# A change to a kernel

A Trainium2 kernel in raw Bass. Each change is traced through the code before it is run; then its result is given, and at the end why.

## The inputs

From the reference program:

~~~python
D_MODEL = 1024
BATCH = 1
SEQ = 256
DEPTH = 2
DEC_BATCH = 8
DEC_SEQ = 4
PAST_LEN = 1024
PAGE_SIZE = 128
HEAD_DIM = 64
ROT_DIM = HEAD_DIM // 4
ROPE_THETA = 500000.0
EPS = 1e-6
BLK = 128
NEG = -1e30
H_A = 8
Q_LORA = 384
KV_LORA = 256
NOPE_A = 64
ROPE_A = 32
V_A = 64
MLA_SCALE = (NOPE_A + ROPE_A) ** -0.5
H_B = 8
DIL_PATTERNS = ((128, 1), (512, 4), (2048, 16))
B_WINDOW = 2048
H_C = 16
KV_C = 4
C_WINDOW = 128
F_DENSE = 2816
N_EXPERTS = 8
TOP_K = 2
F_EXPERT = 3584
N_AB = (DEPTH + 1) // 2
N_C = DEPTH // 2
OFF_KV = Q_LORA
OFF_KR = Q_LORA + KV_LORA
OFF_B = Q_LORA + KV_LORA + ROPE_A
D_IN_AB = OFF_B + 3 * H_B * HEAD_DIM
D_CAT_AB = H_A * V_A + H_B * HEAD_DIM
D_QKV_C = (H_C + 2 * KV_C) * HEAD_DIM
kernel_name = 'hybrid_mla_dilated_swa_sink_moe_step'
F32 = jnp.float32
~~~

The reference program's inputs, by name, type and shape:

~~~text
x_prompt: float32 [1, 256, 1024]
x_sample: float32 [8, 4, 1024]
c_prompt: float32 [1, 1024]
c_sample: float32 [8, 1024]
cache_mla_ckv: float32 [1, 80, 128, 256]
cache_mla_krope: float32 [1, 80, 128, 32]
cache_b_k: float32 [1, 8, 1024, 8, 64]
cache_b_v: float32 [1, 8, 1024, 8, 64]
cache_c_k: float32 [1, 8, 128, 4, 64]
cache_c_v: float32 [1, 8, 128, 4, 64]
page_table: int32 [8, 8]
w_ada: float32 [2, 1024, 6144]
b_ada: float32 [2, 6144]
g_pre_mix: float32 [2, 1024]
g_post_mix: float32 [2, 1024]
g_pre_ffn: float32 [2, 1024]
g_post_ffn: float32 [2, 1024]
w_in_ab: float32 [1, 1024, 2208]
g_q_a: float32 [1, 384]
w_q_b: float32 [1, 384, 768]
g_kv_a: float32 [1, 256]
w_kv_b: float32 [1, 256, 8, 128]
w_out_ab: float32 [1, 1024, 1024]
w_ffd_in: float32 [1, 1024, 5632]
w_ffd_out: float32 [1, 2816, 1024]
w_qkv_c: float32 [1, 1024, 1536]
sinks_c: float32 [1, 16]
w_out_c: float32 [1, 1024, 1024]
w_router: float32 [1, 1024, 8]
b_router: float32 [1, 8]
w_moe_in: float32 [1, 8, 1024, 7168]
w_moe_out: float32 [1, 8, 3584, 1024]
~~~

## The kernel

This version passes the check below. Parts that the changes do not touch are left out, as marked.

~~~python
from contextlib import ExitStack
import numpy as np
import concourse.bass as bass
from concourse import mybir
F32 = mybir.dt.float32
I32 = mybir.dt.int32
U32 = mybir.dt.uint32
ALU = mybir.AluOpType
ACT = mybir.ActivationFunctionType
AX_X = mybir.AxisListType.X
D, P, KD = 1024, 128, 8
NTP, NB, TS = 256, 8, 4
NS = NB * TS
NT = NTP + NS
# ... lines 15 to 19 left out
FD, NE, FE = 2816, 8, 3584
NFD, NFE = FD // P, FE // P
# ... lines 22 to 24 left out
NA1 = 12
MLA_SCALE = float(NOPE + RA) ** -0.5
# ... lines 27 to 40 stand in the diff
C_EPS = C_CM + 128
NCST = C_EPS + 1
M_A, M_B, M_C, M_SB, M_NA, M_NB = 0, 384, 768, 1152, 1152 + BCOLS, 1152 + BCOLS + 256
NMSK = M_NB + 256
def shape_constants():
    f = np.float32
    c = np.zeros((P, NCST), f)
# ... lines 48 to 54 stand in the diff
    for half, at in ((RA // 2, C_RA), (HD // 8, C_RB)):
        inv = f(THETA) ** (-np.arange(half, dtype=f) / f(half))
        for t in range(3):
            ang = pos[t].astype(f)[:, None] * inv.astype(f)[None, :]
            cos, sin = np.cos(ang).astype(f), np.sin(ang).astype(f)
# ... lines 60 to 82 left out
def ring_plan():
    plan = [("ada0", j, 1) for j in range(12)]
# ... lines 85 to 103 left out
    at, arrived, total = {}, {}, [0] * NSLOT
    for n, (kind, j, dmas) in enumerate(plan):
        total[n % NSLOT] += 16 * dmas
        at[(kind, j)] = n
# ... lines 108 to 114 left out
def ada1_steps():
    u0 = units_of_layer0()
    at = [u for u in range(-1, len(u0) - 1) if u0[u + 1][0] in ("As", "Bs")]
    return {u: j for j, u in enumerate(at[:NA1])}
def units_of_layer1():
    out = []
    for i in range(8):
        out += [("Cs", i), ("Cp", 2 * i), ("Cp", 2 * i + 1)]
# ... lines 123 to 129 stand in the diff
    NU = len(units)
    rows_of = {"Ap": 128, "Bp": 128, "Cp": 128, "As": 32, "Bs": 32, "Cs": 64}
    ktiles_of = {"As": NPG, "Bs": 5, "Cs": 1}
    ctx = ExitStack()
    with ctx:
        def sb(name, shape, dt=F32):
# ... lines 136 to 143 stand in the diff
        o_or_q = sb("o_or_q", [P, KD * NT])
        rinv_rstd = sb("rinv_rstd", [P, 2 * NT])
        rinv, rstd = rinv_rstd[:, 0:NT], rinv_rstd[:, NT:2 * NT]
        mod = sb("mod", [P, 2, 48, 9])
        coef = sb("coef", [P, 4, KD, 9])
        cst = sb("cst", [P, NCST])
# ... lines 150 to 164 left out
        fT = work[:, 2304:4608].rearrange("p (k n) -> p k n", k=KD)
# ... lines 166 to 204 left out
                [gqkv[0:CB * NT_ADA, 0:WA], rinv_rstd[0:CB * NT_ADA, 0:WA]]]
        probsT = mixview(768).rearrange("p (b n) -> p b n", b=2)
# ... lines 207 to 224 stand in the diff
        topf = rt[:, 72:78].rearrange("p (t n) -> p t n", t=3)
        gate = rt[:, 84:96].rearrange("p (t n) -> p t n", t=3)
        oh = rt[:, 96:144].rearrange("p (w t n) -> p w t n", w=2, t=3)
        mask = rt[:, 144:168].rearrange("p (t n) -> p t n", t=3)
        gates = rt[:, 168:195].rearrange("p (n t) -> p n t", t=3)
        posm = rt[:, 195:222].rearrange("p (n t) -> p n t", t=3)
        cur = rt[:, 222:228].rearrange("p (w t) -> p w t", w=2)
        pm_t = rt[:, 232:256].rearrange("p (t n) -> p t n", t=3)
        cnt = rt[:, 256:264]
        passes = rt[:, 265:266]
        passes_i = rt[:, 267:268].bitcast(I32)
        silu_d = z[:, 22 * NT:23 * NT]
        ps = ctx.enter_context(nc.psum_tensor("ps", [P, 8 * 512], F32))
        def bank(i, n=512, at_=0, rows=P):
# ... lines 239 to 245 stand in the diff
        s_pt = sem("page_table_loaded")
        x_tp, x_cp = sem("x_transposed"), sem("x_copied")
        c_silu, c_tp, c_cp = sem("c_silu"), sem("c_transposed"), sem("c_copied")
        sq_done, sq_added, stat_done, std_done = sem("squares_done"), sem("squares_added"), sem("sums_done"), sem("std_done")
        h_part, h_done, x_upd = sem("h_before_shift"), sem("h_done"), sem("x_updated")
        ada_done, ada_row, ada_tp, ada_add = sem("ada_done"), sem("ada_rows_copied"), sem("ada_transposed"), sem("ada_added")
        z_done, z_cp, z_rdy = sem("z_done"), sem("z_copied"), sem("z_ready")
        t_done, t_cpA, t_cpV = (sem("mixer_transposes_done"), sem("mixer_transposes_copied_act"),
                               sem("mixer_transposes_copied_vec"))
        q_done, q_cp, q_rope = sem("q_done"), sem("q_copied"), sem("q_roped")
        qn_rdy = sem("qn_ready")
        bd_rdy = sem("block_diagonal_ready")
        kt_tp = [sem("cache_transposed_even"), sem("cache_transposed_odd")]
        kt_cp = [sem("cache_copied_even"), sem("cache_copied_odd")]
        sc_done, sc_cp, mx_done, ex_done, pr_done = (sem("scores_done"), sem("scores_copied"), sem("max_done"),
                                                     sem("exp_done"), sem("probs_done"))
        pt_tp, pt_cp, pv_done, pv_cp = (sem("probs_transposed"), sem("probsT_copied"), sem("pv_done"),
                                        sem("pv_copied"))
        ob_done, ob_cp = sem("b_rows_done"), sem("b_rows_copied")
        oa_done, oa_cp = sem("oa_done"), [sem("oa_copied_act"), sem("oa_copied_vec")]
        f_done, f_cp = sem("f_done"), sem("f_copied")
        gu_done, si_done, act_done = sem("gate_up_done"), sem("silu_done"), sem("act_done")
        y_tp, y_cp, s_out = sem("y_transposed"), sem("y_copied"), sem("stored")
        s_out0 = sem("stored_layer0")
        s_out1 = sem("stored_layer1")
        chain_v = sem("vector_chain")
# ... lines 272 to 280 stand in the diff
        chain_e = sem("vector_chain_experts")
        KT_BANKS = (7, 6, 2)
# ... lines 283 to 303 left out
        def t_copies(engine, copy, act, t0, t1):
            for t in range(t0, t1):
                if by_act(t) == act:
                    dst, r0, r1, n = t_dst[t]
                    engine.wait_ge(t_done, t + 1)
                    copy(dst, ps[r0:r1, 512 * (4 + t % 4):512 * (4 + t % 4) + n]).then_inc(t_cpA if act else t_cpV, 1)
# ... lines 310 to 325 left out
        for kind, j, _n in plan:
# ... lines 327 to 339 left out
        def _(sp):
# ... lines 341 to 361 left out
            def put(kind, j):
# ... lines 363 to 365 left out
                if kind == "in_ab":
                    c0, w = ((0, 384), (384, 288), (672, 512), (1184, 512), (1696, 512))[j]
# ... lines 368 to 375 left out
                elif kind in ("bk", "bv"):
                    src = t_in["cache_b_k" if kind == "bk" else "cache_b_v"][0, j].rearrange("s h d -> s (h d)")
# ... lines 378 to 380 left out
                elif kind == "mla":
                    ck, kr = t_in["cache_mla_ckv"][0], t_in["cache_mla_krope"][0]
                    with sp.Fori(0, NPG) as i:
                        page = sp.value_load(ptab[0:1, bass.ds(NPG * j + i, 1)], min_val=0, max_val=ck.shape[0] - 1)
                        sp.dma_start(ring[:, n % NSLOT, bass.ds(256 * i, 256)],
                                     ck[bass.ds(page, 1), :, :].rearrange("a s c -> (a s) c")).then_inc(s, 16)
                        sp.dma_start(ring[:, n % NSLOT, bass.ds(2048 + 64 + 96 * i, 32)],
                                     kr[bass.ds(page, 1), :, :].rearrange("a s c -> (a s) c")).then_inc(s, 16)
# ... lines 389 to 413 left out
            sp.wait_ge(s_pt, 16)
            for kind, j, _n in plan[12:]:
# ... lines 416 to 454 stand in the diff
            gp.dma_start(gqkv[:, 0:QL], t_in["g_q_a"].broadcast_to([P, QL])).then_inc(s_ld, 16)
            gp.dma_start(gqkv[:, QL:QL + KV], t_in["g_kv_a"].broadcast_to([P, KV])).then_inc(s_ld, 16)
            gp.dma_start(sinks[:, :], t_in["sinks_c"].broadcast_to([P, HC])).then_inc(s_ld, 16)
            gp.dma_start(brout[:, :], t_in["b_router"].broadcast_to([P, NE])).then_inc(s_ld, 16)
# ... lines 459 to 463 left out
            def store(dst, src, s):
                gp.dma_start(dst, src).then_inc(s, 16)
# ... lines 466 to 481 left out
            for kk in range(2):
                cols = slice(512 * kk, 512 * kk + 512)
                gp.wait_ge(y_cp, 3 * kk + 3)
# ... lines 485 to 491 left out
        def _(pe):
            mm, tp = nc.tensor.matmul, nc.tensor.transpose
# ... lines 494 to 852 left out
            for j in range(3):
                landed("qkv_c", j)
                wt = chunk("qkv_c", j, 0, 4096).rearrange("p (k m) -> p k m", k=KD)
                for t, (t0, n) in enumerate(TILES):
                    if nz >= 19:
                        pe.wait_ge(z_cp, nz - 3)
                    for k in range(KD):
                        if nz == 15:
                            pe.wait_ge(h_done, 16 + k + 1)
# ... lines 862 to 868 stand in the diff
            pe.wait_ge(z_rdy, 11)
            for k in range(2):
                tp_tiles(lambda t, n: z_c[0:n, t, 1024 + 128 * k:1152 + 128 * k], 128)
            copied(pe, nt - 1)
# ... lines 873 to 882 stand in the diff
                for k in range(KD):
                    if t == 0:
                        pe.wait_ge(h_done, 24 + k + 1)
                    last = mm(bank(0, 8, 8 * t, n), hT[:, k, t0:t0 + n], wrout[:, k, :], start=(k == 0), stop=(k == KD - 1))
# ... lines 887 to 896 left out
            for t in range(3):
                for tt in range(t + 1):
                    last = mm(bank(1, 8, 8 * t), cst[:, C_UP:C_UP + 128] if tt == t else ones, mask[:, tt, :],
                              start=(tt == 0), stop=(tt == t))
# ... lines 901 to 991 stand in the diff
            npass = pe.value_load(passes_i[0:1, :], min_val=1, max_val=MAXPASS)
            with pe.If(npass > 1):
                with pe.Fori(1, npass) as p_:
# ... lines 995 to 1001 stand in the diff
                pe.wait_ge(x_upd, 24 + 4 * kk + 4)
                for t, (t0, n) in enumerate(TILES):
                    for k in range(4):
                        last = tp(bank(3 * kk + t, 128, 128 * k, n), xT[:, 4 * kk + k, t0:t0 + n], ident)
                    last.then_inc(y_tp, 1)
        @block.scalar
        def _(act):
            def fn(out, in_, f, **kw):
                return nc.scalar.activation(out, in_, f, **kw)
            def fn_copy(out, in_):
                return fn(out, in_, ACT.Copy)
            def std(n):
                act.wait_ge(stat_done, n + 1)
                fn(rstd[:, :], bank(7, NT), ACT.Sqrt, scale=1.0 / D, bias=cst[:, C_EPS:C_EPS + 1]).then_inc(std_done, 1)
# ... lines 1016 to 1019 left out
            def f_out(L, n):
                for k in range(KD):
                    act.wait_ge(f_done, 8 * L + k + 1)
                    fn(sq[:, k, :], bank(4 + k % 2, NT), ACT.Square).then_inc(sq_done, 1)
                    fn(fT[:, k, :], bank(4 + k % 2, NT), ACT.Copy).then_inc(f_cp, 1)
# ... lines 1025 to 1031 left out
            fn(cstok, ctok, ACT.Silu).then_inc(c_silu, 1)
# ... lines 1033 to 1116 left out
            def unit_out(u):
# ... lines 1118 to 1132 left out
                elif kind == "Bs":
                    for r in range(2):
                        for j in range(4):
                            c0 = 512 * (3 + u % 2) + 32 * j + 4 * (2 * j + r)
                            last = fn(oT[64 * r:64 * r + 64, 4 + j, tok:tok + TS], ps[64 * r:64 * r + 64, c0:c0 + 4], ACT.Copy)
                else:
                    for r in range(2):
                        for j in range(2):
                            c0 = 512 * out_bank(u) + 64 * j + 16 * (2 * j + r)
# ... lines 1142 to 1182 left out
            for h in range(0, HA, 2):
                act.wait_ge(oa_done, h + 1)
                fn(oT[0:64, h // 2, :], ps[0:64, 512 * (h % 4):512 * (h % 4) + NT], ACT.Copy).then_inc(oa_cp[0], 1)
# ... lines 1186 to 1188 left out
            for f in range(NFD):
# ... lines 1190 to 1192 left out
                fn(silu_d, bank(2 * (f % 2), NT), ACT.Silu).then_inc(si_done, 1)
# ... lines 1194 to 1196 left out
            for j in range(3):
                for t, (t0, n) in enumerate(TILES):
                    act.wait_ge(z_done, nz + 1)
                    out, src = z_c[0:n, t, 512 * j:512 * j + 512], bank(nz % 4, 512, 0, n)
                    if j < 2:
                        out = out.rearrange("p (r a d) -> p a r d", a=2, r=4)
                        src = src.rearrange("p (a r d) -> p a r d", a=2, r=4)
                    fn(out, src, ACT.Copy).then_inc(z_cp, 1)
# ... lines 1205 to 1211 left out
            for t, (t0, n) in enumerate(TILES):
                for kk in range(2):
                    i = 2 * t + kk
                    act.wait_ge(htok_tp, i + 1)
                    fn(htok[t][0:n, 512 * kk:512 * kk + 512], bank(4 + i % 2, 512, 0, n), ACT.Copy).then_inc(htok_cp, 1)
            act.wait_ge(lg_cp, 1)
# ... lines 1218 to 1250 stand in the diff
            npass = act.value_load(passes_i[0:1, :], min_val=1, max_val=MAXPASS)
# ... lines 1252 to 1258 stand in the diff
            std(7)
            for i in range(6):
                kk, t = i // 3, i % 3
                n = TILES[t][1]
                act.wait_ge(y_tp, i + 1)
                fn(htok[t][0:n, 512 * kk:512 * kk + 512], bank(i, 512, 0, n), ACT.Copy).then_inc(y_cp, 1)
        @block.vector
        def _(dve):
# ... lines 1267 to 1276 left out
            def pre_norm(n, l, w):
# ... lines 1278 to 1286 left out
                V.tensor_tensor(sample(hT), sample(hT), per_batch(sh), ALU.add).then_inc(h_part, 1)
                for k in range(KD):
                    V.scalar_tensor_tensor(out=hT[:, k, 0:NTP], in0=xT[:, k, 0:NTP], scalar=coef[:, 2 * w, k, 0:1],
                                           in1=rinv[:, 0:NTP], op0=ALU.mult, op1=ALU.mult).then_inc(h_part, 1)
# ... lines 1291 to 1301 left out
            def post_norm(n, m, w):
# ... lines 1303 to 1316 left out
                base = nv[0]
# ... lines 1318 to 1328 left out
            def coefficients(l):
                for w in range(2):
                    for i, (name, blk) in enumerate((("pre", 8), ("post", 16))):
                        g = vecT[:, 96 + 32 * w + 16 * i + 8 * l:96 + 32 * w + 16 * i + 8 * l + 8].unsqueeze(2).broadcast_to([P, 8, 9])
                        src = mod[:, l, 24 * w + blk:24 * w + blk + 8, :]
# ... lines 1334 to 1429 left out
            def unit_max(u):
# ... lines 1431 to 1441 left out
                scale = MLA_SCALE if kind[0] == "A" else HD_SCALE
# ... lines 1443 to 1524 left out
            for h in range(1, HA, 2):
                dve.wait_ge(oa_done, h + 1)
                V.tensor_copy(oT[64:128, h // 2, :], ps[64:128, 512 * (h % 4):512 * (h % 4) + NT]).then_inc(oa_cp[1], 1)
            post_norm(1, 0, 0)
            pre_norm(2, 0, 1)
            for f in range(NFD):
                dve.wait_ge(si_done, f + 1)
                V.tensor_tensor(actd[:, f, :], bank(2 * (f % 2) + 1, NT), silu_d, ALU.mult).then_inc(act_done, 1)
# ... lines 1533 to 1555 left out
            V.memset(oh, 0.0)
            V.memset(gate, 0.0)
# ... lines 1558 to 1564 stand in the diff
                last = V.tensor_tensor(logit[0:n, t, :], bank(0, 8, 8 * t, n), brout[0:n, :], ALU.add)
            link(last)
            for t, (t0, n) in enumerate(TILES):
# ... lines 1568 to 1581 left out
            V.tensor_tensor(mask, oh[:, 0, :, :], oh[:, 1, :, :], ALU.add).then_inc(msk_done, 1)
# ... lines 1583 to 1603 left out
            ne = [0]
            def elink(ins, base):
                ne[0] += 1
                ins.then_inc(chain_e, 1)
                dve.wait_ge(chain_e, base + ne[0])
            def choose(e, gathered, turned, base):
                if gathered is not None:
                    dve.wait_ge(e_gat, gathered)
                    dve.wait_ge(e_ptp, turned)
                V.tensor_copy(cur[:, 0:1, :], posm[:, bass.ds(e, 1), :])
                elink(V.tensor_copy(cur[:, 1:2, :], gates[:, bass.ds(e, 1), :]), base)
                for t in range(3):
                    last = V.tensor_scalar(pick[:, t, :], iota_c, cur[:, 0, t:t + 1], None, ALU.is_equal)
# ... lines 1617 to 1644 stand in the diff
            pass_body(0, 0, 1)
            dve.wait_ge(pass_rdy, 1)
            npass = dve.value_load(passes_i[0:1, :], min_val=1, max_val=MAXPASS)
            with dve.If(npass > 1):
                with dve.Fori(1, npass) as p_:
                    dve.wait_ge(e_pick, 9 * p_)
                    ne[0] = 0
                    base = 10 * p_ - 1
# ... lines 1653 to 1659 stand in the diff
_INS = ["x_prompt", "x_sample", "c_prompt", "c_sample", "cache_mla_ckv", "cache_mla_krope", "cache_b_k", "cache_b_v",
        "cache_c_k", "cache_c_v", "page_table", "w_ada", "b_ada", "g_pre_mix", "g_post_mix", "g_pre_ffn", "g_post_ffn",
# ... lines 1662 to 1670 left out
def kernel(**inputs):
# ... lines 1672 to 1675 left out
    cst, msk = shape_constants()
    for name, a in [(n, inputs[n]) for n in _INS] + [("cst", cst), ("msk", msk)]:
        a = np.ascontiguousarray(a)
        arrays[f"in_{name}"] = a
        t_in[name] = nc.dram_tensor(f"in_{name}", a.shape, mybir.dt.from_np(a.dtype), kind="ExternalInput").ap()
# ... lines 1681 to 1685 left out
~~~

## The check

Each version is built for the chip and then run in the instruction-level simulator with its race detector on. The run must end, and the outputs must be finite and agree with the reference within bounds. A version can fail by a data race, a semaphore race, a deadlock, NaN or inf, wrong values, a read of memory that it has not written, or a refusal by the build. The simulator fills memory that was never written with NaN and refuses most reads of bytes that still belong to an earlier tile.

## Change 1, to the kernel above

~~~diff
--- before.py
+++ after.py
@@ -27,14 +27,18 @@
 HD_SCALE = float(HD) ** -0.5
 EPS, NEG = 1e-6, -1e30
 THETA = 500000.0
-CAP = 144
+NARROW, EXTRA = 64, 32
+CAP = P + EXTRA
 MAXPASS = -(-NT // CAP)
-CX = CAP - P
+PICK = CAP + 2 * P
+FCH = FE // 512
 SLOT = 4096
 NSLOT = 4
-OSLOT = 14 * 256
+NMSLOT = 7
+MIX = 14336
+TAIL = NMSLOT * SLOT
 BCOLS = 5 * 128
-C_ID, C_ONE, C_UP, C_IC, C_I8 = 0, 128, 256, 384, 384 + CAP
+C_ID, C_ONE, C_UP, C_IC, C_I8 = 0, 128, 256, 384, 384 + PICK
 C_RA = C_I8 + 8
 C_RB = C_RA + 3 * 64
 C_CM = C_RB + 3 * 32
@@ -48,7 +52,7 @@
     c[:, C_ID:C_ID + 128] = np.eye(P)
     c[:, C_ONE:C_ONE + 128] = 1
     c[:, C_UP:C_UP + 128] = np.triu(np.ones((P, P)), 1)
-    c[:, C_IC:C_IC + CAP] = np.arange(CAP)
+    c[:, C_IC:C_IC + PICK] = np.concatenate([np.arange(CAP), np.arange(P) % NARROW, P + np.arange(P) % EXTRA])
     c[:, C_I8:C_I8 + 8] = np.arange(8)
     c[:, C_EPS] = EPS
     pos = [np.arange(128), 128 + np.arange(128), PAST + np.arange(128) % TS]
@@ -123,7 +127,8 @@
     return out
 def build(nc, t_in, t_out):
     plan, at, arrived, ring_total = ring_plan()
-    NPLAN = len(plan)
+    def slot_at(kind, j):
+        return at[(kind, j)] % NSLOT
     ada1 = ada1_steps()
     units = units_of_layer0() + units_of_layer1()
     NU0 = len(units_of_layer0())
@@ -136,8 +141,9 @@
             return ctx.enter_context(nc.sbuf_tensor(name, shape, dt))
         def sem(name):
             return ctx.enter_context(nc.semaphore(name))
-        ring = sb("ring", [P, NSLOT, SLOT])
-        mix = sb("mix", [P, 4 * OSLOT])
+        big = sb("big", [P, NSLOT * SLOT + MIX])
+        ring = big[:, 0:NSLOT * SLOT].rearrange("p (s n) -> p s n", s=NSLOT)
+        mix = big[:, NSLOT * SLOT:NSLOT * SLOT + MIX]
         xT = sb("xT", [P, KD, NT])
         work = sb("work", [P, 3 * KD * NT])
         z = sb("z", [P, 6624])
@@ -207,18 +213,27 @@
         qbd = mixview(1024)
         qbd0 = qbd.rearrange("p (b j n) -> p b j n", b=NB, j=4)
         qbd1 = qbd.rearrange("p (b j n) -> p b j n", b=NB, j=2)
-        oring = mix[:, 0:4 * OSLOT].rearrange("p (s n) -> p s n", s=4)
-        acte = z[:, 0:28 * CAP].rearrange("p (f n) -> p f n", f=28)
-        hsel = z[:, 28 * CAP:36 * CAP].rearrange("p (k n) -> p k n", k=KD)
-        oeT = z[:, 36 * CAP:44 * CAP].rearrange("p (k n) -> p k n", k=KD)
-        sil = z[:, 44 * CAP:46 * CAP].rearrange("p (b n) -> p b n", b=2)
-        otok = [work[:, 0:D], work[0:CX, D:2 * D]]
+        slots = (slot_at("qkv_c", 2), slot_at("c_cache", 0), 4, 5, 6, slot_at("out_c", 0), slot_at("out_c", 1))
+        def wslot(c):
+            n = slots[c % NMSLOT]
+            return big[:, n * SLOT:n * SLOT + SLOT]
+        actT = [z[:, 0:FCH * 256].rearrange("p (j n) -> p j n", j=FCH),
+                z[:, FCH * 256:FCH * 512].rearrange("p (j n) -> p j n", j=FCH),
+                z[:, FCH * 512:FCH * 640].rearrange("p (j n) -> p j n", j=FCH)]
+        hsel = z[:, FCH * 640:FCH * 640 + KD * CAP].rearrange("p (k n) -> p k n", k=KD)
+        a_at = FCH * 640 + KD * CAP
+        a_tok = [z[:, a_at:a_at + 256], z[:, a_at + 256:a_at + 512], z[:, a_at + 512:a_at + 640]]
+        tail = big[:, TAIL:NSLOT * SLOT + MIX]
+        sil = [tail[:, 0:256], tail[:, 256:512], tail[:, 512:640]]
+        putT = [tail[:, 640:640 + NT], tail[:, 640 + NT:640 + 2 * NT]]
+        rt = tail[:, 640 + 2 * NT:2048]
+        otok = [work[:, 0:512], work[:, 512:1024], work[:, 1024:1280]]
         gpl = work[:, 2 * D:2 * D + 2]
         cnt_i = work[0:1, 2 * D + 8:2 * D + 16].bitcast(I32)
         htok = [work[:, 4608:4608 + D], work[:, 4608 + D:4608 + 2 * D], o_or_q[:, 0:D]]
-        pick = o_or_q[:, D:D + 3 * CAP].rearrange("p (t n) -> p t n", t=3)
-        putT = [o_or_q[:, D + 3 * CAP:D + 3 * CAP + NT], o_or_q[0:CX, D + 3 * CAP + NT:D + 3 * CAP + 2 * NT]]
-        rt = o_or_q[:, D + 3 * CAP + 2 * NT:2304]
+        pick = o_or_q[:, D:D + 3 * PICK].rearrange("p (t n) -> p t n", t=3)
+        E_BANK = ((0, 1, 2), (3, 1, 2))
+        G_BANK = (0, 1, 3)
         logit = rt[:, 0:24].rearrange("p (t n) -> p t n", t=3)
         top = rt[:, 24:48].rearrange("p (t n) -> p t n", t=3)
         topi = rt[:, 48:72].bitcast(U32).rearrange("p (t n) -> p t n", t=3)
@@ -239,7 +254,7 @@
             return ps[0:rows, 512 * i + at_:512 * i + at_ + n]
         ident = cst[:, C_ID:C_ID + 128]
         ones = cst[:, C_ONE:C_ONE + 128]
-        iota_c = cst[:, C_IC:C_IC + CAP]
+        iota_c = cst[:, C_IC:C_IC + PICK]
         s_in = [sem(f"ring_in{i}") for i in range(NSLOT)]
         s_ld, s_ldm = sem("loaded"), sem("loaded_vectors")
         s_xload = sem("x_loaded")
@@ -272,9 +287,10 @@
         htok_tp, htok_cp, lg_done, lg_cp = sem("htok_transposed"), sem("htok_copied"), sem("logits_done"), sem("logits_copied")
         ge_done, msk_done, pos_done, pass_rdy = sem("gate_exp_done"), sem("route_masks_done"), sem("positions_done"), sem("passes_ready")
         e_gu, e_si, e_act = sem("e_gate_up_done"), sem("e_silu_done"), sem("e_act_done")
-        e_in, e_used = [sem(f"oring_in{i}") for i in range(4)], sem("oring_used")
-        e_half, e_ocp = sem("e_out_first_half_done"), sem("e_out_copied")
-        e_tp, e_tcpA, e_tcpV = sem("e_out_transposed"), sem("e_out_tok_copied_act"), sem("e_out_tok_copied_vec")
+        e_in = [sem(f"expert_weights_in{i}") for i in range(NMSLOT)]
+        e_g, e_o = sem("e_gate_weights_used"), sem("e_out_weights_used")
+        e_t, e_tcA, e_tcV = sem("e_act_turned"), sem("e_act_turned_copied_act"), sem("e_act_turned_copied_vec")
+        e_ocA, e_ocV = sem("e_out_copied_act"), sem("e_out_copied_vec")
         e_cb, e_add = sem("combine_done"), sem("combine_added")
         e_pick, e_gat, e_gcpA, e_gcpV = sem("pick_ready"), sem("gathered"), sem("gather_copied_act"), sem("gather_copied_vec")
         e_ptp, e_pcp = sem("put_transposed"), sem("put_copied")
@@ -416,39 +432,39 @@
                 put(kind, j)
             wi = t_in["w_moe_in"][0].rearrange("e (k p) m -> p e k m", p=P)
             wo = t_in["w_moe_out"][0].rearrange("e (f p) m -> p e f m", p=P)
-            def expert_loads(it, i, half):
-                e = 2 * i + half
-                def put_in(j):
-                    c = 14 * half + j
-                    sl = (NPLAN + c) % NSLOT
-                    sp.wait_ge(e_gu, 56 * it + (2 * c + 2))
-                    for g in range(2):
-                        src = wi[:, bass.ds(e, 1), :, g * FE + 256 * j:g * FE + 256 * j + 256].rearrange("p a k m -> p (a k) m")
-                        sp.dma_start(ring[:, sl, 2048 * g:2048 * g + 2048].rearrange("p (k m) -> p k m", k=KD),
-                                     src).then_inc(s_in[sl], 16)
+            def expert_loads(it, e):
+                def put_in(j, g):
+                    src = wi[:, bass.ds(e, 1), :, g * FE + 512 * j:g * FE + 512 * j + 512].rearrange("p a k m -> p (a k) m")
+                    c = 2 * j + g
+                    sp.dma_start(wslot(c).rearrange("p (k m) -> p k m", k=KD), src).then_inc(e_in[c % NMSLOT], 16)
                 def put_out(q):
-                    sp.wait_ge(e_used, 16 * it + (8 * half + q + 1))
-                    src = wo[:, bass.ds(e, 1), 14 * (q % 2):14 * (q % 2) + 14, 256 * (q // 2):256 * (q // 2) + 256]
-                    sp.dma_start(oring[:, q % 4, :].rearrange("p (f m) -> p f m", f=14),
-                                 src.rearrange("p a f m -> p (a f) m")).then_inc(e_in[q % 4], 16)
-                for j in range(4):
-                    put_in(j)
-                for q in range(4):
-                    put_out(q)
-                for j in range(4, 14):
-                    put_in(j)
-                for q in range(4, 8):
+                    src = wo[:, bass.ds(e, 1), 4 * q:4 * q + 4, :].rearrange("p a f m -> p (a f) m")
+                    sp.dma_start(wslot(q).rearrange("p (f m) -> p f m", f=4), src).then_inc(e_in[q], 16)
+                for c in range(2 * FCH):
+                    j, g = c // 2, c % 2
+                    if c < NMSLOT:
+                        sp.wait_ge(e_o, NMSLOT * it + (c + 1))
+                    elif (c - NMSLOT) % 2 == 0:
+                        sp.wait_ge(e_g, FCH * it + ((c - NMSLOT) // 2 + 1))
+                    else:
+                        sp.wait_ge(e_gu, 3 * FCH * it + 3 * ((c - NMSLOT) // 2 + 1))
+                    put_in(j, g)
+                for q in range(FCH):
+                    j, g = (q + NMSLOT) // 2, (q + NMSLOT) % 2
+                    if g:
+                        sp.wait_ge(e_gu, 3 * FCH * it + 3 * (j + 1))
+                    else:
+                        sp.wait_ge(e_g, FCH * it + (j + 1))
                     put_out(q)
             def pass_body(it0):
-                with sp.Fori(0, NE // 2) as i:
-                    for half in range(2):
-                        expert_loads(it0 + i, i, half)
+                with sp.Fori(0, NE) as e:
+                    expert_loads(it0 + e, e)
             pass_body(0)
             sp.wait_ge(pass_rdy, 1)
             npass = sp.value_load(passes_i[0:1, :], min_val=1, max_val=MAXPASS)
             with sp.If(npass > 1):
                 with sp.Fori(1, npass) as p_:
-                    pass_body(4 * p_)
+                    pass_body(NE * p_)
         @block.gpsimd
         def _(gp):
             gp.dma_start(ptab[:, :], t_in["page_table"].rearrange("b g -> (b g)").rearrange("(a n) -> a n", a=1)).then_inc(s_pt, 16)
@@ -862,7 +878,7 @@
                         last = mm(bank(nz % 4, 512, 0, n), hT[:, k, t0:t0 + n], wt[:, k, :], start=(k == 0), stop=(k == KD - 1))
                     last.then_inc(z_done, 1)
                     nz += 1
-            mm(bank(7, 4), ident, ones[:, 0:4], start=True, stop=True).then_inc(e_gu, 2)
+            mm(bank(7, 4), ident, ones[:, 0:4], start=True, stop=True).then_inc(e_o, 1)
             pe.wait_ge(z_rdy, 8)
             for k in range(8):
                 tp_tiles(lambda t, n: z_c[0:n, t, 128 * k:128 * k + 128], 128)
@@ -873,10 +889,9 @@
             pe.wait_ge(bd_rdy, 2)
             attention1()
             pe.wait_ge(pv_cp, NU)
-            mm(bank(3, 4), ident, ones[:, 0:4], start=True, stop=True).then_inc(e_used, 4)
-            mm(bank(3, 4), ident, ones[:, 0:4], start=True, stop=True).then_inc(e_gu, 2)
+            mm(bank(3, 4), ident, ones[:, 0:4], start=True, stop=True).then_inc(e_o, 4)
             linear_out(2, "out_c", 4, KD, oT)
-            mm(bank(3, 4), ident, ones[:, 0:4], start=True, stop=True).then_inc(e_gu, 4)
+            mm(bank(3, 4), ident, ones[:, 0:4], start=True, stop=True).then_inc(e_o, 2)
             sums(5)
             sums(6)
             for t, (t0, n) in enumerate(TILES):
@@ -901,91 +916,129 @@
             for tt in range(3):
                 last = mm(bank(1, 8, 24), ones, mask[:, tt, :], start=(tt == 0), stop=(tt == 2))
             last.then_inc(pos_done, 1)
-            def gather(idx, k0=0, k1=KD):
+            def gather(idx):
                 pe.wait_ge(e_pick, idx)
-                for k in range(k0, k1):
+                for k in range(KD):
                     for t, (t0, n) in enumerate(TILES):
-                        last = mm(bank(k // 3, CAP, CAP * (k % 3)), htok[t][0:n, 128 * k:128 * k + 128], pick[0:n, t, :],
-                                  start=(t == 0), stop=(t == 2))
-                if k1 == KD:
-                    last.then_inc(e_gat, 1)
-            def turn_choice(adds):
-                pe.wait_ge(e_add, adds)
-                for w, (c0, c) in enumerate(((0, P), (P, CX))):
+                        last = mm(bank(G_BANK[k // 3], CAP, CAP * (k % 3)), htok[t][0:n, 128 * k:128 * k + 128],
+                                  pick[0:n, t, 0:CAP], start=(t == 0), stop=(t == 2))
+                last.then_inc(e_gat, 1)
+            def turn_choice(it, wide):
+                pe.wait_ge(e_add, NE * it + 2)
+                for b, c0 in ((5, 0), (6, CAP + P)) if wide else ((5, CAP),):
                     for t, (t0, n) in enumerate(TILES):
-                        tp(bank(6 + w, n, t0, c), pick[0:n, t, c0:c0 + c], ident[0:n, 0:n])
+                        tp(bank(b, n, t0), pick[0:n, t, c0:c0 + P], ident[0:n, 0:n])
                     for t, (t0, n) in enumerate(TILES):
-                        last = mm(bank(6 + w, 1, 300, c), pick[0:n, t, c0:c0 + c], cur[0:n, 1, t:t + 1], start=(t == 0), stop=(t == 2))
+                        last = mm(bank(b, 1, 300), pick[0:n, t, c0:c0 + P], cur[0:n, 1, t:t + 1], start=(t == 0), stop=(t == 2))
                 last.then_inc(e_ptp, 1)
-            def ffn_in(it, half, rows):
-                for j in range(14):
-                    c = 14 * half + j
-                    sl = (NPLAN + c) % NSLOT
-                    times = sum(1 for q in range(c + 1) if q % NSLOT == c % NSLOT)
-                    pe.wait_ge(s_in[sl], 224 * it + (ring_total[sl] + 32 * times))
-                    w = ring[:, sl, :].rearrange("p (g k m) -> p g k m", g=2, k=KD)
-                    for fb in range(2):
-                        f = 2 * j + fb
-                        pe.wait_ge(e_act, 56 * it + (28 * half + f + 1))
-                        for g in range(2):
+            def weights_in(it, c):
+                pe.wait_ge(e_in[c % NMSLOT], 48 * it + 16 * (c // NMSLOT + 1))
+            def act_turn(it, j, wide):
+                pe.wait_ge(e_act, 3 * FCH * it + (3 * j + 6))
+                if j:
+                    pe.wait_ge(e_tcA, FCH * it + j)
+                    pe.wait_ge(e_tcV, FCH * it + j)
+                for i in range(2):
+                    last = tp(bank(4, 128, 128 * i), a_tok[0][:, 128 * i:128 * i + 128], ident)
+                if wide:
+                    for i in range(2):
+                        tp(bank(4, 128, 256 + 128 * i), a_tok[1][:, 128 * i:128 * i + 128], ident)
+                    last = tp(bank(2, 128, 256), a_tok[2][:, 0:128], ident)
+                last.then_inc(e_t, 1)
+            def ffn_in(it, wide):
+                for j in range(FCH):
+                    b0, b1, b2 = E_BANK[j % 2]
+                    for g in range(2):
+                        c = 2 * j + g
+                        weights_in(it, c)
+                        w = wslot(c).rearrange("p (k m) -> p k m", k=KD)
+                        if j >= 2 and g == 0:
+                            pe.wait_ge(e_act, 3 * FCH * it + (3 * j - 2))
+                        if not wide:
                             for k in range(KD):
-                                last = mm(bank(f % 4, rows, CAP * g), w[:, g, k, 128 * fb:128 * fb + 128], hsel[:, k, 0:rows],
+                                for a in range(2):
+                                    last = mm(ps[64 * a:64 * a + 64, 512 * b0 + 256 * g:512 * b0 + 256 * g + 256],
+                                              hsel[:, k, 0:NARROW], w[:, k, 256 * a:256 * a + 256], start=(k == 0), stop=(k == KD - 1))
+                            if g:
+                                last.then_inc(e_gu, 3)
+                            else:
+                                last.then_inc(e_g, 1)
+                                if j:
+                                    act_turn(it, j - 1, wide)
+                            continue
+                        for a, b in enumerate((b0, b1)):
+                            if j and g == 0 and a == 1:
+                                act_turn(it, j - 1, wide)
+                            for k in range(KD):
+                                last = mm(bank(b, 256, 256 * g), hsel[:, k, 0:P], w[:, k, 256 * a:256 * a + 256],
                                           start=(k == 0), stop=(k == KD - 1))
-                        last.then_inc(e_gu, 1)
-                    if j == 6:
-                        turn_choice(16 * it + (8 * half + 2))
-            def ffn_out(it, half, rows):
-                for q in range(8):
-                    pr, f2 = q // 2, q % 2
-                    pe.wait_ge(e_in[q % 4], 64 * it + (32 * half + 16 * (q // 4) + 16))
-                    pe.wait_ge(e_act, 56 * it + (28 * half + 14 * f2 + 14 + 4))
-                    w = oring[:, q % 4, :].rearrange("p (f m) -> p f m", f=14)
-                    for m in range(2):
-                        if f2 == 0 and pr:
-                            pe.wait_ge(e_ocp, 16 * it + (8 * half + 2 * pr + m - 1))
-                        for f in range(14):
-                            last = mm(bank(4 + m, rows), w[:, f, 128 * m:128 * m + 128], acte[:, 14 * f2 + f, 0:rows],
-                                      start=(f2 == 0 and f == 0), stop=(f2 == 1 and f == 13))
-                        if f2 == 1 and m == 0:
-                            last.then_inc(e_half, 1)
-                    last.then_inc(e_used, 1)
-            def out_transposes(it, half):
-                pe.wait_ge(e_ocp, 16 * it + (8 * half + 8))
-                pe.wait_ge(e_pcp, 2 * it + (half + 1))
-                for k in range(KD):
-                    tp(bank(6 + k // 4, 128, 128 * (k % 4)), oeT[:, k, 0:P], ident)
-                    last = tp(bank(3 + 2 * (k // 4), 128, 128 * (k % 4), CX), oeT[:, k, P:CAP], ident)
-                last.then_inc(e_tp, 1)
-            def combine(it, half, wide):
-                pe.wait_ge(e_tcpA, 4 * it + (2 * half + 2))
-                pe.wait_ge(e_tcpV, 4 * it + (2 * half + 2))
-                for k in range(KD):
-                    if k >= 3:
-                        pe.wait_ge(e_add, 16 * it + (8 * half + k))
-                    out = bank((6, 7, 5)[k % 3], NT)
-                    last = mm(out, otok[0][:, 128 * k:128 * k + 128], putT[0], start=True, stop=not wide)
+                            if g:
+                                last.then_inc(e_gu, 1)
+                        for k in range(KD):
+                            for r in range(4):
+                                last = mm(ps[32 * r:32 * r + 32, 512 * b2 + 128 * g:512 * b2 + 128 * g + 128],
+                                          hsel[:, k, P:CAP], w[:, k, 128 * r:128 * r + 128], start=(k == 0), stop=(k == KD - 1))
+                        last.then_inc(e_gu if g else e_g, 1)
+                    if j == 2:
+                        turn_choice(it, wide)
+            def ffn_out(it, wide):
+                pe.wait_ge(e_pcp, it + 1)
+                for q in range(FCH):
+                    weights_in(it, 2 * FCH + q)
+                    pe.wait_ge(e_tcA, FCH * it + (q + 1))
+                    pe.wait_ge(e_tcV, FCH * it + (q + 1))
+                    w = wslot(q).rearrange("p (f m) -> p f m", f=4)
+                    for i in range(4):
+                        first, final = q == 0 and i == 0, q == FCH - 1 and i == 3
+                        half, m = i // 2, i % 2
+                        for d in range(2):
+                            if wide:
+                                last = mm(bank(5 + d), actT[half][:, q, 128 * m:128 * m + 128], w[:, i, 512 * d:512 * d + 512],
+                                          start=first, stop=final)
+                            else:
+                                last = mm(ps[64 * d:64 * d + 64, 512 * 5:512 * 6],
+                                          actT[0][:, q, 128 * m + 64 * half:128 * m + 64 * half + 64],
+                                          w[:, i, 512 * d:512 * d + 512], start=first, stop=final)
+                        if wide:
+                            for r in range(4):
+                                last = mm(ps[32 * r:32 * r + 32, 512 * 7:512 * 7 + 256], actT[2][:, q, 32 * i:32 * i + 32],
+                                          w[:, i, 256 * r:256 * r + 256], start=first, stop=final)
+                    last.then_inc(e_o, 1)
+                    if q == 0:
+                        act_turn(it, FCH - 1, wide)
+            def combine(it, wide):
+                pe.wait_ge(e_ocA, it + 1)
+                pe.wait_ge(e_ocV, it + 1)
+                for i, k in enumerate((0, 4, 1, 5, 2, 6, 3, 7)):
+                    if i >= 3:
+                        pe.wait_ge(e_add, NE * it + i)
+                    out = bank((5, 6, 7)[i % 3], NT)
+                    d = k // 4
+                    c0 = 128 * (k % 4)
                     if wide:
-                        last = mm(out, otok[1][:, 128 * k:128 * k + 128], putT[1], start=False, stop=True)
+                        r = k // 2
+                        mm(out, otok[d][:, c0:c0 + 128], putT[0], start=True, stop=False)
+                        last = mm(out, otok[2][32 * r:32 * r + 32, 128 * (k % 2):128 * (k % 2) + 128], putT[1][32 * r:32 * r + 32, :],
+                                  start=False, stop=True)
+                    else:
+                        last = mm(out, otok[0][64 * d:64 * d + 64, c0:c0 + 128], putT[0][64 * d:64 * d + 64, :], start=True, stop=True)
                     last.then_inc(e_cb, 1)
-            def expert(it, i, p_, half):
-                pe.wait_ge(e_gcpA, 2 * it + p_ + (half + 1))
-                pe.wait_ge(e_gcpV, 2 * it + p_ + (half + 1))
-                wide = pe.value_load(cnt_i[0:1, bass.ds(2 * i + half, 1)], min_val=0, max_val=NT) > p_ * CAP + P
-                def body(rows):
-                    ffn_in(it, half, rows)
-                    ffn_out(it, half, rows)
-                    gather(2 * it + p_ + (half + 2), 0, 3)
-                    out_transposes(it, half)
-                    gather(2 * it + p_ + (half + 2), 3, KD)
-                    combine(it, half, rows > P)
+            def expert(it, e, p_):
+                pe.wait_ge(e_gcpA, it + p_ + 1)
+                pe.wait_ge(e_gcpV, it + p_ + 1)
+                wide = pe.value_load(cnt_i[0:1, bass.ds(e, 1)], min_val=0, max_val=NT) > p_ * CAP + NARROW
+                def body(wide):
+                    ffn_in(it, wide)
+                    ffn_out(it, wide)
+                    gather(it + p_ + 2)
+                    combine(it, wide)
                 with pe.If(wide):
-                    body(CAP)
+                    body(True)
                 with pe.Else():
-                    body(P)
+                    body(False)
             def pass_body(it0, p_):
-                with pe.Fori(0, NE // 2) as i:
-                    for half in range(2):
-                        expert(it0 + i, i, p_, half)
+                with pe.Fori(0, NE) as e:
+                    expert(it0 + e, e, p_)
             pe.wait_ge(pass_rdy, 1)
             gather(1)
             pass_body(0, 0)
@@ -995,7 +1048,7 @@
                     pe.wait_ge(e_gcpA, 9 * p_)
                     pe.wait_ge(e_gcpV, 9 * p_)
                     gather(9 * p_ + 1)
-                    pass_body(4 * p_, p_)
+                    pass_body(NE * p_, p_)
             pe.wait_ge(e_add, 64 * npass + 2)
             sums(7)
             for kk in range(2):
@@ -1218,33 +1271,34 @@
             fn(gate[:, :, 1:2], gate[:, :, 0:1], ACT.Exp).then_inc(ge_done, 1)
             def gather_copy(idx):
                 act.wait_ge(e_gat, idx)
-                fn(hsel[:, 0:3, :], bank(0, 3 * CAP).rearrange("p (k n) -> p k n", k=3), ACT.Copy)
-                fn(hsel[:, 6:8, :], bank(2, 2 * CAP).rearrange("p (k n) -> p k n", k=2), ACT.Copy).then_inc(e_gcpA, 1)
-            def expert(it, p_, half):
-                for f in range(NFE):
-                    act.wait_ge(e_gu, 56 * it + (28 * half + f + 9))
-                    act.wait_ge(e_act, 56 * it + (28 * half + f + 3))
-                    fn(sil[:, f % 2, :], bank(f % 4, CAP), ACT.Silu).then_inc(e_si, 1)
-                    if f == 15:
-                        act.wait_ge(e_ptp, 2 * it + (half + 1))
-                        for w, c in enumerate((P, CX)):
-                            fn(putT[w], bank(6 + w, NT, 0, c), ACT.Copy)
-                            last = fn(gpl[0:c, w:w + 1], bank(6 + w, 1, 300, c), ACT.Copy)
+                fn(hsel[:, 0:3, :], bank(G_BANK[0], 3 * CAP).rearrange("p (k n) -> p k n", k=3), ACT.Copy)
+                fn(hsel[:, 6:8, :], bank(G_BANK[2], 2 * CAP).rearrange("p (k n) -> p k n", k=2), ACT.Copy).then_inc(e_gcpA, 1)
+            def expert(it, p_):
+                def turned_copy(j):
+                    act.wait_ge(e_t, FCH * it + (j + 1))
+                    fn(actT[2][:, j, :], bank(2, 128, 256), ACT.Copy).then_inc(e_tcA, 1)
+                for j in range(FCH):
+                    if j:
+                        turned_copy(j - 1)
+                    if j == 3:
+                        act.wait_ge(e_ptp, it + 1)
+                        for w in range(2):
+                            fn(putT[w], bank(5 + w, NT), ACT.Copy)
+                            last = fn(gpl[:, w:w + 1], bank(5 + w, 1, 300), ACT.Copy)
                         last.then_inc(e_pcp, 1)
-                for pr in range(4):
-                    act.wait_ge(e_half, 8 * it + (4 * half + pr + 1))
-                    fn(oeT[:, 2 * pr, :], bank(4, CAP), ACT.Copy).then_inc(e_ocp, 1)
-                    act.wait_ge(e_used, 16 * it + (8 * half + 2 * pr + 6))
-                    fn(oeT[:, 2 * pr + 1, :], bank(5, CAP), ACT.Copy).then_inc(e_ocp, 1)
-                act.wait_ge(e_pcp, 2 * it + (half + 1))
-                act.wait_ge(e_tp, 2 * it + (half + 1))
-                for kk in range(2):
-                    fn(otok[0][:, 512 * kk:512 * kk + 512], bank(6 + kk), ACT.Copy, scale=gpl[:, 0:1]).then_inc(e_tcpA, 1)
-                gather_copy(2 * it + p_ + (half + 2))
+                    for i, b in enumerate(E_BANK[j % 2]):
+                        act.wait_ge(e_gu, 3 * FCH * it + (3 * j + i + 1))
+                        act.wait_ge(e_act, 3 * FCH * it + (3 * j + i + 1))
+                        fn(sil[i], bank(b, 256 if i < 2 else 128), ACT.Silu).then_inc(e_si, 1)
+                turned_copy(FCH - 1)
+                act.wait_ge(e_o, FCH * it + (FCH + NMSLOT))
+                act.wait_ge(e_pcp, it + 1)
+                fn(otok[0], bank(5), ACT.Copy, scale=gpl[:, 0:1])
+                fn(otok[2], bank(7, 256), ACT.Copy, scale=gpl[:, 1:2]).then_inc(e_ocA, 1)
+                gather_copy(it + p_ + 2)
             def pass_body(it0, p_):
-                with act.Fori(0, NE // 2) as i:
-                    for half in range(2):
-                        expert(it0 + i, p_, half)
+                with act.Fori(0, NE) as e:
+                    expert(it0 + e, p_)
             gather_copy(1)
             pass_body(0, 0)
             act.wait_ge(pass_rdy, 1)
@@ -1252,7 +1306,7 @@
             with act.If(npass > 1):
                 with act.Fori(1, npass) as p_:
                     gather_copy(9 * p_ + 1)
-                    pass_body(4 * p_, p_)
+                    pass_body(NE * p_, p_)
             act.wait_ge(e_add, 64 * npass + 2)
             for k in range(KD):
                 fn(sq[:, k, :], fT[:, k, :], ACT.Square).then_inc(sq_done, 1)
@@ -1558,7 +1612,7 @@
             V.memset(posm, -1.0)
             V.memset(topf, 0.0)
             V.memset(gates, 0.0).then_inc(e_add, 2)
-            V.memset(cnt, 0.0).then_inc(e_act, 4)
+            V.memset(cnt, 0.0).then_inc(e_act, 3)
             link(V.memset(fT, 0.0))
             dve.wait_ge(lg_done, 1)
             for t, (t0, n) in enumerate(TILES):
@@ -1617,28 +1671,34 @@
                 last.then_inc(e_pick, 1)
             def gather_copy(idx):
                 dve.wait_ge(e_gat, idx)
-                V.tensor_copy(hsel[:, 3:6, :], bank(1, 3 * CAP).rearrange("p (k n) -> p k n", k=3)).then_inc(e_gcpV, 1)
-            def expert(it, i, p_, half, base):
-                for f in range(NFE):
-                    dve.wait_ge(e_si, 56 * it + (28 * half + f + 1))
-                    V.tensor_tensor(acte[:, f, :], bank(f % 4, CAP, CAP), sil[:, f % 2, :], ALU.mult).then_inc(e_act, 1)
-                    if f == 17:
-                        choose(2 * i + (half + 1), 2 * it + p_ + (half + 1), 2 * it + (half + 1), base)
-                dve.wait_ge(e_pcp, 2 * it + (half + 1))
-                dve.wait_ge(e_tp, 2 * it + (half + 1))
-                for kk in range(2):
-                    V.tensor_scalar(otok[1][:, 512 * kk:512 * kk + 512], bank(3 + 2 * kk, 512, 0, CX), gpl[0:CX, 1:2], None,
-                                    ALU.mult).then_inc(e_tcpV, 1)
-                gather_copy(2 * it + p_ + (half + 2))
-                for k in range(KD):
-                    dve.wait_ge(e_cb, 16 * it + (8 * half + k + 1))
-                    V.tensor_tensor(fT[:, k, :], bank((6, 7, 5)[k % 3], NT), fT[:, k, :], ALU.add).then_inc(e_add, 1)
+                V.tensor_copy(hsel[:, 3:6, :], bank(G_BANK[1], 3 * CAP).rearrange("p (k n) -> p k n", k=3)).then_inc(e_gcpV, 1)
+            def expert(it, e, p_, base):
+                def turned_copy(j):
+                    dve.wait_ge(e_t, FCH * it + (j + 1))
+                    V.tensor_copy(actT[0][:, j, :], bank(4, 256))
+                    V.tensor_copy(actT[1][:, j, :], bank(4, 256, 256)).then_inc(e_tcV, 1)
+                for j in range(FCH):
+                    if j:
+                        turned_copy(j - 1)
+                    if j == 4:
+                        choose(e + 1, it + p_ + 1, it + 1, base)
+                    for i, b in enumerate(E_BANK[j % 2]):
+                        w = 256 if i < 2 else 128
+                        dve.wait_ge(e_si, 3 * FCH * it + (3 * j + i + 1))
+                        V.tensor_tensor(a_tok[i], bank(b, w, w), sil[i], ALU.mult).then_inc(e_act, 1)
+                turned_copy(FCH - 1)
+                dve.wait_ge(e_o, FCH * it + (FCH + NMSLOT))
+                dve.wait_ge(e_pcp, it + 1)
+                V.tensor_scalar(otok[1], bank(6), gpl[:, 0:1], None, ALU.mult).then_inc(e_ocV, 1)
+                gather_copy(it + p_ + 2)
+                for i, k in enumerate((0, 4, 1, 5, 2, 6, 3, 7)):
+                    dve.wait_ge(e_cb, NE * it + (i + 1))
+                    V.tensor_tensor(fT[:, k, :], bank((5, 6, 7)[i % 3], NT), fT[:, k, :], ALU.add).then_inc(e_add, 1)
             def pass_body(it0, p_, base):
-                with dve.Fori(0, NE // 2) as i:
+                with dve.Fori(0, NE) as e:
                     ne[0] = 0
-                    for half in range(2):
-                        expert(it0 + i, i, p_, half, base + 2 * i)
-                assert ne[0] == 2
+                    expert(it0 + e, e, p_, base + e)
+                assert ne[0] == 1
             ne[0] = 0
             choose(0, None, None, 0)
             gather_copy(1)
@@ -1653,7 +1713,7 @@
                     elink(V.tensor_scalar(posm[:, :, :], posm[:, :, :], float(-CAP), None, ALU.add), base)
                     choose(0, 9 * p_, 8 * p_, base)
                     gather_copy(9 * p_ + 1)
-                    pass_body(4 * p_, p_, 10 * p_ + 1)
+                    pass_body(NE * p_, p_, 10 * p_ + 1)
             dve.wait_ge(e_add, 64 * npass + 2)
             post_norm(7, 3, 1)
     return nc
~~~

### Trace

1. Hunks in order.
- Constants: `NARROW, EXTRA = 64, 32`, CAP 160, MAXPASS 2, PICK 416, FCH 7, NMSLOT 7, MIX 14336, TAIL 28672; the iota becomes 416 wide in three parts.
- `slot_at` added; `ring` and `mix` become views of `big` (same total).
- New views: `wslot` in `big`; `actT`, `hsel`, `a_tok` in `z`; `sil`, `putT`, `rt` in `tail`; `otok` in `work`; `pick` 3×416; `E_BANK`, `G_BANK`.
- Semaphores: `e_in[0..6]`, `e_g`, `e_o`, `e_t`, `e_tcA/V`, `e_ocA/V`.
- SP: 14 in-chunks and 7 out-chunks per expert through 7 slots.
- PE: pre-increments on `e_o` (1, 4, 2); new `gather`, `turn_choice`, `act_turn`, `ffn_in`, `ffn_out`, `combine`.
- ACT and DVE: matching expert bodies; `e_act` starts at 3.

2. Shapes. `z`: 4480 + 1280 = 5760 = `a_at`, +640 = 6400 ≤ 6624. `pick` ends at 1024 + 1248 = 2272 ≤ 2304. `tail` is 30720 − 28672 = 2048 wide; `rt` is 1216..2048 = 832 ≥ 268. A gather bank holds 3×160 = 480 ≤ 512. `cst` grows by 272 floats, about 1 KiB per partition; the total cannot be formed from the printed lines.

3. Slot releases. `wait_ge(e_o, 7*it + c+1)` at it=0: value 1 frees `qkv_c` 2's slot after the qkv matmuls. Values 2..5 free `c_cache` and slots 4..6 after `pv_cp ≥ NU`. Values 6, 7 free the `out_c` slots after `linear_out`. At it=1, c=0 waits 8, the increment of `ffn_out` q=0, the last reader of slot 0. c=7 waits `e_g ≥ 1` (chunk 0 used); c=8 waits `e_gu ≥ 3` (chunk 1 used, since the third increment follows all three matmul groups). `put_out(0)` waits `e_gu ≥ 12` (chunk 7, j=3, g=1); `put_out(6)` waits `e_gu ≥ 21` (chunk 13). Each `e_in` gains 3×16 = 48 per expert, matching `48*it + 16*(c//7+1)`. The first memsets of `rt` in the `mix` tail come after lines that are left out.

4. Progress. `act_turn(j)` waits `e_act ≥ 21it+3j+6`: 3 plus the three products of j. In the wide form it is issued at j+1, g=0, a=1, after PE has given all `e_gu` of j. ACT silu (j,i) waits `e_act ≥ 3j+i+1`, the product (j−1,i). `turn_choice` is at j=2 and ACT waits `e_ptp` at j=3. `choose` at j=4 waits the same value. `ffn_out` q=6 needs `e_tc ≥ 7`, given after `act_turn(6)` at q=0. ACT waits `e_o ≥ 7it+14`, the end of `ffn_out`. No cycle results.

5. Does PE overwrite banks 1 and 2 too early? At j=1 no `j >= 2` wait applies, but a=1 follows `act_turn(0)`, which waits for all products of j=0. For j≥2, `e_act ≥ 3j−2` equals 3+3(j−2)+1, the product (j−2,0) on b0. These pairs are ordered.

6. Bank 2 shared by a transpose and accumulation. At j=1: `tp(bank(2,128,256), ...)` increments `e_t`; ACT then runs `fn(actT[2][:, j, :], bank(2, 128, 256), Copy)`. PE goes on without a wait: 8 matmuls into bank 1, then `mm(ps[32r:32r+32, 512*b2 + 128*g ...])` with b2=2, columns 0..127, on all four quadrants. Does anything hold these writes behind ACT's read? The waits between are `weights_in` at g=1 only, and SP's load of chunk 3 at it=0 waits on `e_o`, not on ACT. `e_tcA ≥ j` is waited only in the next `act_turn`. So a PE write and an ACT read of bank 2 are unordered, on disjoint columns (0..255 against 256..383). The Trainium skill page "PSUM — Partial Sum Buffer" says different columns of the same bank and quadrant still collide. This occurs only in the wide branch.

7. Is wide taken? `cnt > p_*CAP + 64`. 288 tokens × 2 choices = 576 over 8 experts averages 72, so at least one expert exceeds 64 in pass 0. The wide branch therefore runs, and step 6 is met at its j=1.

8. Other bank pairs. In wide, ACT silu (j,0) reads bank 0 after `e_gu` 3j+1, while PE writes bank 1, then bank 2: distinct banks. DVE product (j,0) reads bank 0 after `e_si`, while ACT reads bank 1. Product (j,1) on bank 1 runs beside silu on bank 2: distinct. Bank 4: DVE reads it after `e_t`, and PE rewrites it after `e_tcV ≥ j`. At j=6, `act_turn(6)` writes bank 2 after product (6,2). The gather banks 0, 1, 3 avoid bank 2, and `gather` follows `ffn_out`, whose q=6 waits `e_tcA ≥ 7`. Bank 2 is the single shared case so far.

9. Banks 5 to 7. `turn_choice` waits `e_add ≥ 8it+2`, so the previous adds are done. `ffn_out` waits `e_pcp`. `combine` waits `e_ocA` and `e_ocV`; i≥3 waits `e_add ≥ 8it+i` = 2 + (i−2) adds, which covers add i−3 on the same bank. In narrow, consecutive matmuls use row tiles 0..63 and 64..127 into different banks. In wide, bank 5 takes a full-row matmul, then a 32-row tile at partition 32r.

10. Narrow branch reads. ACT and DVE always read bank 1, bank 2, bank 4 columns 256..511, bank 6 and bank 7 columns 0..255. If a narrow expert runs first, bank 2 holds data from earlier matmuls, such as those of `mm(bank(nz % 4, 512...))`; column coverage of the rest lies in lines left out. Those results feed `actT[1]`, `actT[2]`, `otok[1]` and `otok[2]`, which narrow does not use. In narrow, PE at j+2 writes b0 after `e_act ≥ 3j+4`, an ordered pair.

11. SBUF hazards. `a_tok[i]` rewritten by product (j+1,i): DVE's `turned_copy(j)` waits `e_t`, after the transposes. `gpl` and `putT` are rewritten at j=3 after `e_ptp`, which follows `e_add` of the previous expert. `hsel` is rewritten after `e_gat`, which follows `ffn_in` on PE. DVE's two copies and ACT's copies write disjoint bytes. `pick` is rewritten by `choose` after `e_gat` and `e_ptp`. `cur` is read by `turn_choice` before `e_ptp`.

12. Written bits and legality. A start in bank 0 at g=1 clears bits after group g=0 has ended, and data stays. The transpose into bank 2 precedes the g=0 groups. Interleaved groups sit in separate quadrants. Operands start at partitions 0/32/64/96 with matching `lhsT` and `rhs`; the pointer scales are in SBUF. Values: narrow `actT[0]` column 128m+64·half selects f = 256·half+128m, matching `w[:, i]` with i = 2·half+m.

13. Weighing. Counts, layout and legality close. The one open pair is step 6: ACT's read of bank 2 columns 256..383 against PE's writes to columns 0..255, reached on every wide expert and certain to be unordered. If the detector works per bank it reports this as a conflict; if it works per byte, the columns are disjoint and the run would likely pass. The forecast is a PSUM bank conflict, with a pass as the main alternative.

Verdict before the run: it fails with a data race (chance of passing: 42 in 100).

### Result

The version failed with a data race.

~~~text
PsumBankConflict: PSUM bank conflict (core 0): Activation READ(ps) and the earlier PE WRITE(ps) both use PSUM bank 2, partitions 0-31, and nothing orders them: the earlier instruction is PE instruction #2978 and engine Activation is only synchronized with PE instructions through #2969.
Prior Instruction I-4789 :  PE Matmult out=[dt.float32@ps_set+1024:[[4096, 32], [1, 128]]] in=[dt.float32@big_set+16384:[[30720, 128], [1, 128]], dt.float32@z_set+4608:[[6624, 128], [1, 32]]] start_tensor_calc=True stop_tensor_calc=False tile_size=(128, 32) tile_position=(0, 0) 
Current Instruction I-9070 : ACT Activation wait:S[e_act_turned]>=R[Activation_tmp_9067] out=[dt.float32@z_set+3584:[[6624, 128], [1, 128]]] in=[dt.float32@ps_set+1280:[[4096, 128], [1, 128]], 0, 1, 0] func=ActivationFunctionType.Copy  update:S[e_act_turned_copied_act]++1
~~~

## Trying a fix

Step 6 found it. Activation's read at `ps_set+1280` into `z_set+3584` is `turned_copy(0)`. PE's earlier write, with weights at `big_set+16384` (slot 4, chunk 2) and `hsel` at 4608, is the j=1, g=0, r=0 start in bank 2. PE must wait for `e_tcA`.

~~~diff
--- before.py
+++ after.py
@@ -975,4 +975,6 @@
                             if g:
                                 last.then_inc(e_gu, 1)
+                        if j and g == 0:
+                            pe.wait_ge(e_tcA, FCH * it + j)
                         for k in range(KD):
                             for r in range(4):
~~~

The new wait puts every later write of bank 2 after the copy of j-1. It cannot deadlock: that copy needs only `e_t`, already given by `act_turn(j - 1)`, and earlier silus whose inputs are complete. At j=0 the previous expert's `ffn_out` has already waited for its last copy. No count or space changes. The remaining risk is a fault hidden behind this one, in the output half, `combine` or a stale bank read by a narrow expert; these appear ordered. Chance of passing: 76 in 100.

The patched version passed the check.

The run confirms that the added wait orders the reported pair and that no second fault shows in the simulator; the patched version was not run on a chip. It cures the fault: PE's g=0 groups into bank 2 now follow ScalarE's copy. It gives up the overlap of that copy with those groups in the wide branch and keeps the whole change.

## Why change 1 failed

The deciding rule stands in the message and in the Trainium skill page "PSUM — Partial Sum Buffer": two engines that access one bank and quadrant at the same time collide even on disjoint columns. On a chip an overlap would raise `PSUM_COLLISION` and could corrupt the read (not run). Before the change, `out_transposes` was followed by a `gather` into banks 1 and 2, which it had not written, and then by `combine`, which waited on `e_tcpA` and `e_tcpV` before PE wrote those banks again.

The trace in hindsight. Step 6 decided the case and step 7 showed that the wide branch runs (576 / 8 = 72 > 64); both hold. One detail of step 8 is false: the silu and the product (j,0) read bank 0 only for even j and bank 3 for odd j (`E_BANK[j % 2]`); the banks stay distinct, so its conclusion holds. The result settles the doubt in step 13: the message reports a conflict by bank and partitions although the columns are disjoint. Step 2 (space total), step 3 (first memsets of `rt`) and step 10 (written columns read in the narrow branch) rested on left-out lines; the patched version passed in the simulator. The trace named no second fault.

To carry over. When a change puts different columns of one PSUM bank and quadrant to different uses, check that waits, direct or through other engines, order every pair of accesses that two engines make there, such as the copy of a transpose and the next TensorE write; disjoint columns within a bank and quadrant give no protection.
